# A change to a kernel

A Trainium2 kernel in Tile. Each change is traced through the code before it is run; then its result is given, and at the end why.

## The inputs

From the reference program:

~~~python
D_MODEL = 1024
BATCH = 1
SEQ = 128
DEPTH = 2
DEC_BATCH = 1
DEC_SEQ = 1024
PAST_LEN = 128
GRID_W = 64
EPS = 1e-6
D_CONV = 512
CONV_K = 31
NA_HEADS = 8
HEAD_DIM = 64
D_ATT = NA_HEADS * HEAD_DIM
NA_ROWS = 8
NA_COLS = 16
NA_QCB = 16
NA_KCB = NA_QCB + NA_COLS
ATT_SCALE = HEAD_DIM ** -0.5
Q_BLOCK = 128
D_IN_EVEN = 3 * D_CONV + 4 * D_ATT
SPLITS_EVEN = (D_CONV, 2 * D_CONV, 3 * D_CONV, 3 * D_CONV + D_ATT, 3 * D_CONV + 2 * D_ATT, 3 * D_CONV + 3 * D_ATT)
D_POOL = D_MODEL
POOL_WINDOWS = (2, 4, 8, 16)
POOL_GROUPS = 4
POOL_GD = D_POOL // POOL_GROUPS
kernel_name = 'hybrid_conv_natten_pool_diffusion_step'
_drawn_inputs = setup_inputs
def setup_inputs(seed: int = 0) -> dict:
    key = jax.random.key(seed)
    ks = jax.random.split(key, 32)
    def nrm(k, shape, s):
        return jax.random.normal(k, shape, jnp.float32) * s
    d = D_MODEL
    return {
        'x_prompt': nrm(ks[0], (BATCH, SEQ, d), 1.0),
        'x_sample': nrm(ks[1], (DEC_BATCH, DEC_SEQ, d), 1.0),
        'cache_k_0': nrm(ks[2], (DEC_BATCH, PAST_LEN, NA_HEADS, HEAD_DIM), 1.0),
        'cache_v_0': nrm(ks[3], (DEC_BATCH, PAST_LEN, NA_HEADS, HEAD_DIM), 1.0),
        'c': nrm(ks[4], (DEC_BATCH, d), 1.0),
        'c_ctx': nrm(ks[5], (d,), 1.0),
        'norm_g_0': 1.0 + nrm(ks[6], (d,), 0.02),
        'w_ada_0': nrm(ks[7], (d, 3 * d), 0.5 * d ** -0.5),
        'b_ada_0': nrm(ks[8], (3 * d,), 0.02),
        'w_in_0': nrm(ks[9], (d, D_IN_EVEN), d ** -0.5),
        'conv_w_0': nrm(ks[10], (CONV_K, D_CONV), CONV_K ** -0.5),
        'conv_b_0': nrm(ks[11], (D_CONV,), 0.01),
        'conv_ln_g_0': 1.0 + nrm(ks[12], (D_CONV,), 0.02),
        'conv_ln_b_0': nrm(ks[13], (D_CONV,), 0.01),
        'q_norm_0': 1.0 + nrm(ks[14], (HEAD_DIM,), 0.02),
        'k_norm_0': 1.0 + nrm(ks[15], (HEAD_DIM,), 0.02),
        'rpb_0': nrm(ks[16], (NA_HEADS, 2 * NA_ROWS - 1, 2 * NA_COLS - 1), 0.1),
        'w_out_0': nrm(ks[17], (D_CONV + D_ATT, d), (D_CONV + D_ATT) ** -0.5),
        'norm_g_1': 1.0 + nrm(ks[18], (d,), 0.02),
        'w_ada_1': nrm(ks[19], (d, 3 * d), 0.5 * d ** -0.5),
        'b_ada_1': nrm(ks[20], (3 * d,), 0.02),
        'w_in_1': nrm(ks[21], (d, 2 * D_POOL), d ** -0.5),
        'pool_w_1': nrm(ks[22], (POOL_GROUPS, POOL_GD, POOL_GD), POOL_GD ** -0.5),
        'pool_scale_1': 1.0 + nrm(ks[23], (D_POOL,), 0.02),
        'w_out_1': nrm(ks[24], (D_POOL, d), D_POOL ** -0.5),
    }
def setup_inputs(seed=0):
    import zlib
    import numpy as np
    out = dict(_drawn_inputs(seed))
    spreads = {}
    factors = {'cache_k_0': 7.048,
     'cache_v_0': 5.5,
     'norm_g_0': 2.836,
     'conv_b_0': 8.0,
     'conv_ln_g_0': 8.0,
     'conv_ln_b_0': 38.186,
     'q_norm_0': 8.0,
     'k_norm_0': 3.024,
     'rpb_0': 200.0,
     'norm_g_1': 8.0,
     'b_ada_1': 4.28,
     'pool_scale_1': 68.002}
    for name, (base, spread) in spreads.items():
        noise = np.random.default_rng([zlib.crc32(name.encode()), seed]).standard_normal(out[name].shape)
        drawn = base * np.exp(spread * noise) if base else spread * noise
        out[name] = jnp.asarray(drawn.astype(out[name].dtype))
    for name, factor in factors.items():
        out[name] = (out[name] * factor).astype(out[name].dtype)
    return out
~~~

## The kernel

This version passes the check below. Parts that the changes do not touch are left out, as marked.

~~~python
from collections import deque
from contextlib import ExitStack
import numpy as np
import concourse.bass as bass
import concourse.tile as tile
from concourse import mybir
from concourse.masks import make_identity
F32 = mybir.dt.float32
F32R = mybir.dt.float32r
AF = mybir.ActivationFunctionType
ALU = mybir.AluOpType
AX = mybir.AxisListType
P = 128
EPS = 1e-6
NEG = -1e30
D = 1024
G = 384
SLOT = 1536
WUNIT = 1024
V_C, V_CC, V_NG, V_BA, V_CB, V_LG, V_LB, V_PS, V_QN, V_KN = 0, 8, (16, 48), (24, 56), 80, 84, 88, 92, 100, 101
CB = (0, 8, 24, 32)
JT = (0, 1, 1, 2)
RS = ((0, 0, 0, 0, 0, 1, 2, 3), (4, 5, 6, 7, 8, 8, 8, 8))
DR0 = ((7, 6, 5, 4, 3, 3, 3, 3), (3, 3, 3, 3, 3, 2, 1, 0))
def body(tc, A, O):
    nc = tc.nc
    with ExitStack() as ctx:
        const = ctx.enter_context(tc.tile_pool(name="const", bufs=1))
        wp = ctx.enter_context(tc.tile_pool(name="wp", bufs=2))
        arena = ctx.enter_context(tc.tile_pool(name="arena", bufs=1))
        tmpp = ctx.enter_context(tc.tile_pool(name="tmpp", bufs=5))
        smp = ctx.enter_context(tc.tile_pool(name="smp", bufs=8))
        psp = ctx.enter_context(tc.tile_pool(name="psp", bufs=1, space=bass.MemoryType.PSUM))
        _body(tc, nc, A, O, const, wp, arena, tmpp, smp, psp)
def _body(tc, nc, A, O, const, wp, arena, tmpp, smp, psp):
    ve, se, gp, te, sy = nc.vector, nc.scalar, nc.gpsimd, nc.tensor, nc.sync
    uid = [0]
    def nm(s):
        uid[0] += 1
        return f"{s}_{uid[0]}"
    def slot(i, dtype=F32, name="s"):
        return arena.tile([P, SLOT], dtype, tag=f"S{i}", bufs=1, name=nm(name))
    def bank(tag):
        return psp.tile([P, 512], F32, tag=tag, bufs={"mm": 4, "tp": 2, "cv": 2}[tag], name=nm(tag))
    def tmp(name="t"):
        return tmpp.tile([P, 512], F32, tag="t", name=nm(name))
    def small(n=16, name="sm"):
        t = smp.tile([P, 16], F32, tag="sm", name=nm(name))
        return t[:, :n]
    def gr_tile(dtype=F32):
        return const.tile([P, 2048], dtype, tag="gr", name=nm("gr"))
    gr = gr_tile()
    def gtile(i):
        return gr[:, i * 512 : (i + 1) * 512]
    def f(ap):
        return ap.bitcast(F32)
    ident = const.tile([P, P], F32, name="ident")
    make_identity(nc, ident)
    mhalf = const.tile([P, 16], F32, name="mhalf")
    gp.memset(mhalf, -0.5)
    one = const.tile([P, 1], F32, name="one")
    gp.memset(one, 1.0)
    corr = {}
    for w in (2, 4, 8, 16):
        t = const.tile([P, w], F32, name=f"corr{w}")
# ... lines 66 to 71 left out
    for r0, src, n in (
        (V_C, A["c"][0], 8), (V_CC, A["c_ctx"], 8), (V_NG[0], A["norm_g_0"], 8), (V_BA[0], A["b_ada_0"], 24),
    ):
        (se if r0 == V_CC else sy).dma_start(rows[r0 : r0 + n, :P], src.rearrange("(r p) -> r p", p=P))
    XS = (12, 13, 14, 15, 17, 19, 20, 12, 13)
    def x_src(t):
        return A["x_prompt"][0] if t == 8 else A["x_sample"][0, t * P : (t + 1) * P, :]
    xt = {}
    def load_x(t):
        xt[t] = slot(XS[t], name="x")[:, :D]
        last["x"] = sy.dma_start(xt[t], x_src(t)).ins
    def rstd_of(ss, n, scale, width=1):
        r = small(width, "rstd")
        gp.tensor_scalar(r, ss, scale, EPS, ALU.mult, ALU.add)
        gp.tensor_tensor(r, r, mhalf[:, :width], ALU.pow)
        return r
    normal = set()
    def norm_x(t):
        if t in normal:
            return
        normal.add(t)
        if t not in xt:
            load_x(t)
        ss = small(1, "ss")
        se.activation(slot(18, name="junk")[:, :D], xt[t], AF.Square, accum_out=ss)
        r = rstd_of(ss, D, 1.0 / D)
        ve.tensor_scalar(xt[t], xt[t], r, None, ALU.mult)
    last = {}
# ... lines 100 to 102 left out
    V = const.tile([P, NV], F32, name="V")
    vps = bank("tp")
    te.transpose(out=vps[:, :NV0], in_=rows[:NV0, :P], identity=ident[:NV0, :NV0])
# ... lines 106 to 110 left out
    sc = const.tile([P, 8, 2], F32, name="sc")
    ve.tensor_scalar(sc.rearrange("p k c -> p c k"), cu.rearrange("p (c k) -> p c k", c=2), 0.5, None, ALU.mult)
    vq = const.tile([P, 12], F32, name="vq")
    qn8, lgh, lbh = vq[:, 0:1], vq[:, 1:5], vq[:, 5:9]
    kn = V[:, V_KN : V_KN + 1]
    convw = const.tile([P, 4, 32], F32, name="convw")
    rows2, cwn = tmp("rows2"), tmp("cwn")
    knb = const.tile([P, 64], F32, name="knb")
    late = [
        (rows2[r0 - NV0 : r0 - NV0 + n, :P], src.rearrange("(r p) -> r p", p=P))
        for r0, src, n in (
            (V_CB, A["conv_b_0"], 4), (V_NG[1], A["norm_g_1"], 8), (V_BA[1], A["b_ada_1"], 24),
            (V_LG, A["conv_ln_g_0"], 4), (V_LB, A["conv_ln_b_0"], 4), (V_PS, A["pool_scale_1"], 8),
        )
    ]
    for r0, src in ((V_QN, A["q_norm_0"]), (V_KN, A["k_norm_0"])):
# ... lines 127 to 132 left out
    def late_vectors():
        ps = bank("tp")
        te.transpose(out=ps[:, : NV - NV0], in_=rows2[: NV - NV0, :P], identity=ident[: NV - NV0, : NV - NV0])
        ve.tensor_copy(V[:, NV0:], ps[:, : NV - NV0])
        ve.tensor_scalar(qn8, V[:, V_QN : V_QN + 1], 0.125, None, ALU.mult)
        ve.tensor_scalar(lgh, V[:, V_LG : V_LG + 4], 0.5, None, ALU.mult)
        ve.tensor_scalar(lbh, V[:, V_LB : V_LB + 4], 0.5, None, ALU.mult)
        ps = bank("tp")
        for c in range(4):
            te.transpose(out=ps[:, c * 32 : c * 32 + 31], in_=cwn[:31, c * P : (c + 1) * P], identity=ident[:31, :31])
        ve.tensor_scalar(convw[:, :, :31], ps[:, :P].rearrange("p (c k) -> p c k", c=4)[:, :, :31], 0.5, None, ALU.mult)
    def split(raw, n=WUNIT):
        hi = wp.tile([P, WUNIT], F32R, tag="whi", bufs=4, name=nm("whi"))
        lo = wp.tile([P, WUNIT], F32R, tag="wlo", bufs=4, name=nm("wlo"))
        se.copy(hi[:, :n], raw[:, :n])
        ve.tensor_tensor(lo[:, :n], raw[:, :n], f(hi[:, :n]), ALU.subtract)
        return hi.rearrange("p (k c) -> p k c", c=256), lo.rearrange("p (k c) -> p k c", c=256)
    W0_AT = {1: ((0, 0),), 2: ((0, 1), (1, 0)), 3: ((1, 1),)}
    def load_raw0(c, u):
        wi = A["w_in_0"]
        mem = slot((18, 20)[c], name="raw")[:, :WUNIT] if u else None
        return load_raw([wi[:, c * P : (c + 1) * P], wi[:, 512 + c * P : 512 + (c + 1) * P]], (4 * u,), mem)[0]
    def load_raw(srcs, at=None, mem=None):
        raws = []
        nk = srcs[0].shape[0] // P if srcs else 0
        for k0 in at or range(0, nk, 4):
            n = min(4, nk - k0)
            raw = mem if mem is not None else wp.tile([P, WUNIT], F32, tag="raw", bufs=2, name=nm("raw"))
# ... lines 161 to 170 left out
    def wsl(units, part, k, c0, n):
        return units[k // 4][part][:, k % 4, c0 : c0 + n]
    def hsl(hs, part, k, g, a=0, n=G):
        return hs[g][k // 4][part][:, k % 4, a : a + n]
    def chain_ws(out, units, c0, hs, g, nk=8, ks=None):
        for k in ks or range(nk):
            for i, (a, b) in enumerate(((0, 0), (0, 1), (1, 0))):
                te.matmul(out, wsl(units, a, k, c0, P), hsl(hs, b, k, g), start=(k == 0 and i == 0), stop=(k == nk - 1 and i == 2))
    def chain_tok(out, units, hs, t):
        g, a = t // 3, (t % 3) * P
        for k in range(8):
            for i, (p, q) in enumerate(((0, 0), (0, 1), (1, 0))):
                te.matmul(out, hsl(hs, p, k, g, a, P), wsl(units, q, k, 0, 256), start=(k == 0 and i == 0), stop=(k == 7 and i == 2))
    streams, owed = [], [0.0]
    def bg(ns):
        owed[0] += ns
        i = 0
        while owed[0] > 0 and i < len(streams):
            v = next(streams[i], 0)
            if v == 0:
                del streams[i]
            elif v is None:
                i += 1
            else:
                owed[0] -= v
        owed[0] = min(owed[0], 0.0)
    def bg_until(cond):
        while streams and not cond():
            if next(streams[0], 0) == 0:
                del streams[0]
    paq, pad_ = deque(), [0.0]
    def dma_later(dst, src):
        with tc.issue_after(last["x"]):
            last["d"] = sy.dma_start(dst, src)
    def pa(ns):
        pad_[0] += ns
        while paq and pad_[0] > 0:
            cost, fn = paq.popleft()
            fn()
            pad_[0] -= cost
        if not paq:
            pad_[0] = 0.0
    SH = [const.tile([P, 8, 2], F32, name=f"SH{l}") for l in range(2)]
    SC = [const.tile([P, 8, 2], F32, name=f"SC{l}") for l in range(2)]
    gsc = [tc.dram_tile([2, D], F32, name=f"gsc{l}") for l in range(2)]
    def fin_shift(l, dst, src, k0, n):
        b = V[:, V_BA[l] + k0 : V_BA[l] + k0 + n].unsqueeze(2).broadcast_to([P, n, 2])
        ve.tensor_tensor(dst[:, k0 : k0 + n, :], src, b, ALU.add)
    def fin_scale(l, dst, src, k0, n):
        b = V[:, V_BA[l] + 8 + k0 : V_BA[l] + 8 + k0 + n].unsqueeze(2).broadcast_to([P, n, 2])
        g = V[:, V_NG[l] + k0 : V_NG[l] + k0 + n].unsqueeze(2).broadcast_to([P, n, 2])
        ve.tensor_tensor(dst[:, k0 : k0 + n, :], src, b, ALU.add)
        ve.scalar_tensor_tensor(dst[:, k0 : k0 + n, :], dst[:, k0 : k0 + n, :], 1.0, g, ALU.add, ALU.mult)
    WAS = (0, 1, 2, 3, 4, 5, 6, 7, 8, 9, 10, 11, 16, 21, 22, 23)
    ads = [const.tile([P, P], F32, name=f"ads{i}") for i in range(2)]
# ... lines 226 to 229 left out
    X_AT = {3: (3,)}
# ... lines 231 to 236 left out
        for kh in range(2):
# ... lines 238 to 258 left out
        te.transpose(out=adt[:, :98], in_=t[:98, :], identity=ident[:98, :98])
# ... lines 260 to 265 left out
        def __init__(self, ids):
            self.ids, self.i, self.j = ids, 0, 0
            self.t = None
        def w(self):
            self.i += 1
            return slot(self.ids[self.i % 2], name="wad")[:, :D].rearrange("p (k c) -> p k c", c=256)
        def acc(self):
            if self.t is None:
                self.t = [slot(i, name="ada") for i in self.ids[2:]]
            self.j += 1
            return self.t[0][:, (self.j % 2) * 512 : (self.j % 2 + 1) * 512]
        def prod(self, k):
            return self.t[1][:, (k % 2) * 512 : (k % 2 + 1) * 512]
    class TmpMem(SlotMem):
        nk = 2
        def w(self):
            return tmp("wad").rearrange("p (k c) -> p k c", c=256)
        def acc(self):
            self.j += 1
            return gtile(2 + self.j % 2)
        def prod(self, k):
            return gtile(k % 2)
    def ada_block(l, col, fin, mem):
        src = A[f"w_ada_{l}"]
        st = {}
# ... lines 291 to 303 left out
        def end():
            fin(st["acc"])
# ... lines 306 to 310 left out
    def ada_last():
        paq.append((0.0, ada_end.pop()))
    def pa_drain():
        while paq:
            paq.popleft()[1]()
    def cols_fin(l, fin, dst, k0):
        def fn(acc):
            b = bank("tp")
            t = ads[k0 // 2 % 2]
            rows4 = [(32 * (2 * i + c), acc[:, c * 256 + i * P : c * 256 + (i + 1) * P]) for i in range(2) for c in range(2)]
            for r, a in rows4:
                te.matmul(b[r : r + 1, :P], one, a, start=True, stop=True, tile_position=(0, r))
            for r, _ in rows4:
                ve.tensor_copy(t[r : r + 1, :], b[r : r + 1, :P])
            o = bank("tp")
            te.transpose(out=o[:, :97], in_=t[:97, :], identity=ident[:97, :97])
            fin(l, dst, o[:, :P].rearrange("p (i c r) -> p i c r", i=2, c=2)[:, :, :, 0], k0, 2)
        return fn
    def gate_fin(l, q, n):
        def fn(accs):
            b, r, r2 = bank("tp"), tmp("gr"), tmp("gb")
            sy.dma_start(r2[:33, :n], A[f"b_ada_{l}"][2 * D + q * n : 2 * D + (q + 1) * n].unsqueeze(0).broadcast_to([33, n]))
            ve.tensor_scalar(r2[:33, :n], r2[:33, :n], 0.5, None, ALU.mult)
            for c in range(2):
                te.matmul(b[32 * c : 32 * c + 1, :n], one, accs[c], start=True, stop=True, tile_position=(0, 32 * c))
            for c in range(2):
                p = slice(32 * c, 32 * c + 1)
                ve.scalar_tensor_tensor(r[p, :n], b[p, :n], 0.5, r2[p, :n], ALU.mult, ALU.add)
                sy.dma_start(gsc[l][c : c + 1, q * n : (q + 1) * n], r[p, :n])
        return fn
    def halves_fin(fin):
        return lambda acc: fin([acc[:, c * 256 : (c + 1) * 256] for c in range(2)])
# ... lines 343 to 362 left out
    def load_gates(l):
        gt = {}
        for c in range(2):
            for hf in range(2):
                gt[c, hf] = gtile(2 * c + hf)
                sy.dma_start(gt[c, hf], gsc[l][c : c + 1, hf * 512 : (hf + 1) * 512].broadcast_to([P, 512]))
        return gt
    def make_h(g, src, l, hs, then=None):
        for k in range(8):
            if then and k % 2 == 0:
# ... lines 373 to 385 left out
    def hslots(ids):
        return [
            tuple(slot(i, F32R, "h").rearrange("p (k t) -> p k t", t=G) for i in ids[2 * kh : 2 * kh + 2]) for kh in range(2)
        ]
    h0 = {}
    def make_h0(g, then=None):
        for t in range(3 * g, 3 * g + 3):
            norm_x(t)
        h0[g] = hslots(range(4 * g, 4 * g + 4))
        make_h(g, [xt[t] for t in range(3 * g, 3 * g + 3)], 0, h0, then)
    vs = tc.dram_tile([D, 512], F32, name="vscr")
    y0d = tc.dram_tile([9 * P, D], F32, name="y0scr")
    VP = const.tile([P, 512], F32, name="VP")
    US = (21, 22, 23)
    UW = 1198
    PIECES = {0: ((0, G, 0),), 1: ((G, G, 0),), 2: ((2 * G, 256, 0), (1024 + 15, P, 256))}
    zc, za, qkn = {}, {}, {}
    ut = {}
    def silu2(ps, out, n=G):
        th = tmp("th")
        se.activation(th[:, :n], ps, AF.Tanh, scale=0.5)
        ve.scalar_tensor_tensor(out, th[:, :n], 1.0, ps, ALU.add, ALU.mult)
    NPTS = (4, 10, 13, 14)
# ... lines 409 to 415 left out
        pr = z if k == 0 else gr[:, 1200 + (k % 2) * 400 : 1200 + (k % 2) * 400 + G]
# ... lines 417 to 424 left out
    def tap(c, g, k):
        u = ut[c]
        if k == NPTS[c]:
            accs[c, g] = bank("cv")
        z = zc[g][:, c, :]
        for off, n, o in PIECES[g]:
            src = u[:, off + k : off + k + n]
            acc = accs[c, g][:, o : o + n]
            zp = z[:, o : o + n]
            ve.scalar_tensor_tensor(
                zp if k == 30 else acc, src, convw[:, c, k : k + 1], zp if k == NPTS[c] else acc, ALU.mult, ALU.add
            )
# ... lines 437 to 454 left out
    def ln_stream():
        for g in range(3):
            for v in layer_norm(g):
                yield v
            normed.append(g)
    def layer_norm(g):
        st, bs = {}, []
        def stats_in(i):
            b = bank("tp")
            for c in range(4):
                te.transpose(out=b[:, c * P : (c + 1) * P], in_=zc[g][:, c, i * P : (i + 1) * P], identity=ident)
            bs.append(b)
        def stats(i):
            b = bs.pop(0)
            s6, mv = small(6, "bn"), small(2, "mv")
            ve.bn_stats(s6, b)
            ve.bn_aggr(mv, s6)
            r = rstd_of(mv[:, 1:2], 1, 1.0)
            mr = small(1, "mr")
            ve.tensor_scalar(mr, mv[:, 0:1], r, -1.0, ALU.mult, ALU.mult)
            y = gtile(i)
            se.activation(y, b, AF.Identity, bias=mr, scale=r)
            st[i] = y
        def act_in(c):
            b = bank("tp")
            for i in range(3):
                te.transpose(out=b[:, i * P : (i + 1) * P], in_=st[i][:, c * P : (c + 1) * P], identity=ident)
            bs.append(b)
        def act(c):
            b = bs.pop(0)
            x2 = tmp("x2")
            se.activation(x2[:, :G], b[:, :G], AF.Identity, bias=lbh[:, c : c + 1], scale=lgh[:, c : c + 1])
            th = tmp("th")
            se.activation(th[:, :G], x2[:, :G], AF.Tanh)
            ve.scalar_tensor_tensor(zc[g][:, c, :], th[:, :G], 1.0, x2[:, :G], ALU.add, ALU.mult)
# ... lines 490 to 521 left out
                    def then(k):
                        for w, pa_, pb_ in bs:
                            chain_ws(pa_[:, :G], w, 0, h0, g, ks=(k,))
                            chain_ws(pb_[:, :G], w, P, h0, g, ks=(k,))
# ... lines 526 to 541 left out
    def p_v(vb):
# ... lines 543 to 561 left out
        return fn
    def qk_at(t, pr):
        return qkn[t // 3, pr // 2][:, t % 3, (pr % 2) * 256 : (pr % 2) * 256 + 256]
    def p_qk(pr):
# ... lines 566 to 602 left out
    def p_gb(blk):
        def fn(W):
            if blk == 0:
                bg_until(lambda: len(done) >= 3)
                streams.append(ln_stream())
            for s in range(2):
                for g in range(3):
                    if g not in za:
                        za[g] = slot(21 + g, name="za").rearrange("p (k t) -> p k t", t=G)
                    b = bank("mm")
                    chain_ws(b[:, :G], W, s * P, h0, g)
                    silu2(b[:, :G], za[g][:, 2 * blk + s, :])
# ... lines 615 to 617 left out
    def p_ga(W0, W1):
        for g in range(3):
            for i in range(4):
                b = bank("mm")
                chain_ws(b[:, :G], (W0, W1)[i // 2], (i % 2) * P, h0, g)
                bg(1500)
                bg_until(lambda: len(normed) > g)
                t2 = tmp("t2")
                silu2(b[:, :G], t2[:, :G])
                z = zc[g][:, i, :]
                ve.tensor_tensor(z, z, t2[:, :G], ALU.mult)
            attention_ahead(g)
    TB = tc.dram_tile([16, 3, 8, 15, 32], F32, name="tbias")
    def bias_table():
        t = slot(16, name="neg")
        gp.memset(t[:, :1440], NEG)
        dma_later(TB.rearrange("a b c d e -> (a b) (c d e)"), t[:, :1440])
        rp = A["rpb_0"]
        cs = 3 * 8 * 15 * 32
        def fill(jt, cq, n, w0, dw, i0, di):
            dst = bass.AP(TB.tensor, TB.offset + cq * cs + jt * 3840 + w0, [[32, 120], [cs + dw, n], [1, 16]])
            src = bass.AP(rp.tensor, rp.offset + i0, [[31, 120], [di, n], [1, 16]])
            sy.dma_start(dst, src)
        fill(0, 0, 8, 0, 0, 15, -1)
        fill(0, 8, 8, 0, 1, 7, 0)
# ... lines 643 to 645 left out
    EX = tc.dram_tile([8, 16, 3, 8, 256], F32, name="texp")
    def bias_windows():
        for m in range(8):
            sy.dma_start(
                EX[m].rearrange("q j h k -> (q j h) k"),
                TB[:, :, :, 7 - m : 15 - m, :].rearrange("q j h r w -> (q j h) (r w)"),
            )
    hold = {}
    BS = ((0, 1), (8, 9))
    VS = (6, 7)
    QS = ((2, 3), (10, 11), (2, 3), (10, 11))
    KS = ((4, 5), (12, 14), (4, 5), (12, 14))
    KL = 16
    bias = {}
    def bias_init(hf):
        for e in range(2):
            bias[hf, e] = slot(BS[hf][e], name="bias").rearrange("p (j k) -> p j k", k=512)
            win = bias[hf, e][:, :, 128:512] if hf == 0 else bias[hf, e][:, :, 0:384]
            cx = bias[hf, e][:, :, 0:128] if hf == 0 else bias[hf, e][:, :, 384:512]
            (gp if hf else ve).memset(win, NEG)
            (gp if hf else ve).memset(cx, 0.0)
    def bias_load(pr, hf):
        runs = ((0, 5), (5, 6), (6, 7), (7, 8)) if hf == 0 else ((0, 1), (1, 2), (2, 3), (3, 4), (4, 8))
        for e in range(2):
            h = 2 * pr + e
            for a, b in runs:
                off = 128 + RS[0][a] * 32 if hf == 0 else (RS[1][a] - 4) * 32
                m = 7 - DR0[hf][a]
                sy.dma_start(
                    bias[hf, e][a * 16 : b * 16, :, off : off + 256],
                    EX[m : m + b - a, :, :, h, :].rearrange("m q j k -> (m q) j k"),
                )
    vwd = tc.dram_tile([4, 5, P, 512], F32, name="vwin")
    def ctx_v():
        flat = A["cache_v_0"][0].rearrange("m h d -> m (h d)")
        s = flat.rearrange("(r w) c -> r w c", r=4)
        for j in range(4):
            rot = CB[j] % 32
            if rot == 0:
                dma_later(vwd[j, 4], flat)
            else:
                d = vwd[j, 4].rearrange("(r w) c -> r w c", r=4)
                dma_later(d[:, : 32 - rot, :], s[:, rot:, :])
                dma_later(d[:, 32 - rot :, :], s[:, :rot, :])
    def v_windows():
        for j in range(4):
            sy.dma_start(
                vwd[j, 0:4].rearrange("x (r w) c -> (x r) (w c)", r=4),
                vs.rearrange("(g w) c -> g w c", w=64)[:, CB[j] : CB[j] + 32, :].rearrange("g w c -> g (w c)"),
            )
    def v_load(pr):
        vw = {}
        for jj in range(2):
            t = slot(VS[jj], name="vw")[:, :1280].rearrange("p (x c) -> p x c", c=P)
            sy.dma_start(t, vwd[2 * jj : 2 * jj + 2, :, :, pr * P : (pr + 1) * P].rearrange("j x m c -> m (j x) c"))
            for j in range(2):
                vw[2 * jj + j] = [t[:, 5 * j + x, :] for x in range(5)]
        return vw
    qkT = {}
    H = (slice(0, 64), slice(64, 128))
    def prep(pr):
        qs = [slot(i, F32R, "q")[:, :D] for i in QS[pr]]
        qc = tmp("qc")
        qp, ck = qc[:, 0 : 2 * P], qc[:, 2 * P : 3 * P]
        last["ck"] = sy.dma_start(ck, A["cache_k_0"][0].rearrange("m h d -> m (h d)")[:, pr * P : (pr + 1) * P]).ins
        banks = []
        for t0 in (0, 4, 8):
            b = bank("mm")
            for t in range(t0, min(9, t0 + 4)):
                o = b[:, (t - t0) * P : (t - t0 + 1) * P]
                if t < 8:
                    r = 2 * (t - t0)
                    o = b.rearrange("p (j r c) -> p r j c", j=4, c=16)[:, r : r + 2, :, :]
                te.transpose(out=o, in_=qk_at(t, pr)[:, 0:P], identity=ident)
            if t0 < 8:
                raw = tmp("qr")
                se.activation(raw, b, AF.Copy, scale=qn8)
                for e in range(2):
                    a = qs[e][H[e], t0 * P : t0 * P + 512]
                    gp.tensor_scalar(a, raw[H[e]], 1.0, 0.0, ALU.mult, ALU.add)
                    ve.tensor_tensor(qs[e][H[1 - e], t0 * P : t0 * P + 512], raw[H[e]], f(a), ALU.subtract)
            else:
                se.activation(qp[:, :P], b[:, :P], AF.Copy, scale=qn8)
        for t0 in (0, 4, 8):
            b = bank("mm")
            for t in range(t0, min(9, t0 + 4)):
                te.transpose(out=b[:, (t - t0) * P : (t - t0 + 1) * P], in_=qk_at(t, pr)[:, P : 2 * P], identity=ident)
            if t0 == 8:
                te.transpose(out=b[:, P : 2 * P], in_=ck, identity=ident)
            banks.append(b)
        ks = [slot(i, F32R, "k") for i in KS[pr]]
        kl = slot(KL, F32R, "kl") if pr % 2 else klg[0][:, :SLOT]
        b2 = banks[2]
        for i in range(2):
            raw = tmp("kr")
            se.activation(raw, banks[i], AF.Copy, scale=kn)
            o = slice(256 + i * 512, 768 + i * 512)
            for e in range(2):
                gp.tensor_scalar(ks[e][H[e], o], raw[H[e]], 1.0, 0.0, ALU.mult, ALU.add)
                ve.tensor_tensor(kl[H[e], o], raw[H[e]], f(ks[e][H[e], o]), ALU.subtract)
        raw = tmp("cr")
        se.copy(raw[:, :P], b2[:, P : 2 * P])
        cx = raw[:, :P].rearrange("p (r w) -> p r w", w=32).unsqueeze(2).broadcast_to([P, 4, 2, 32])
        for e in range(2):
            h = H[e]
            for o in (0, 1280):
                hv = ks[e][h, o : o + 256].rearrange("p (r a w) -> p r a w", a=2, w=32)
                lv = kl[h, o : o + 256].rearrange("p (r a w) -> p r a w", a=2, w=32)
                gp.tensor_scalar(hv, cx[h], 1.0, 0.0, ALU.mult, ALU.add)
                ve.tensor_tensor(lv, cx[h], f(hv), ALU.subtract)
            gp.dma_start(ks[e][H[1 - e], :], ks[e][h, :])
        se.activation(qp[:, P : 2 * P], b2[:, :P], AF.Copy, scale=kn)
        qkT[pr] = (qs, ks, kl, qp)
    def softmax_rows(p, ps, bias_ap, n):
        st = small(4, "st")
        if bias_ap is not None:
            ve.tensor_tensor_reduce(out=p, in0=ps, in1=bias_ap, scale=1.0, scalar=-3e38, op0=ALU.add, op1=ALU.max, accum_out=st[:, 0:1])
            src = p
        else:
            ve.tensor_reduce(st[:, 0:1], ps, AX.X, ALU.max)
            src = ps
        ve.tensor_scalar(st[:, 1:2], st[:, 0:1], -1.0, None, ALU.mult)
        se.activation(p, src, AF.Exp, bias=st[:, 1:2], accum_out=st[:, 2:3])
        ve.reciprocal(st[:, 3:4], st[:, 2:3])
        gp.tensor_scalar(p, p, st[:, 3:4], 0.0, ALU.mult, ALU.add)
    def za_tok(c, a, n):
        out = []
        while n > 0:
            g = a // G
            m = min(n, (g + 1) * G - a)
            out.append((za[g][:, c, a - g * G : a - g * G + m], m))
            a, n = a + m, n - m
        return out
    klg = []
    def attn_tile(pr, hf, j, vw):
        qs, ks, kl, qp = qkT[pr]
        pts, bs = [], [bank("mm"), bank("mm")]
        o = 0 if hf == 0 else 512
        qo = slice(hf * 512 + j * P, hf * 512 + (j + 1) * P)
        for i in range(2):
            for e in range(2):
                h = slice(0, P) if i == 0 else H[e]
                kv = (kl if i else ks[e])[h, o : o + 1024].rearrange("p (r c) -> p r c", c=64)[:, :, CB[j] : CB[j] + 32]
                te.matmul(bs[e].rearrange("p (r c) -> p r c", c=32), qs[e][h, qo], kv, start=(i == 0), stop=(i == 1))
        p2 = wp.tile([P, 2, 512], F32, tag="whi", bufs=4, name=nm("p"))
        pt = wp.tile([P, 2, 512], F32, tag="wlo", bufs=4, name=nm("pt"))
        st = small(8, "st")
        for e in range(2):
            ve.tensor_tensor_reduce(
                out=p2[:, e, :], in0=bs[e], in1=bias[hf, e][:, JT[j], :], scale=-1.0, scalar=3e38, op0=ALU.add, op1=ALU.min,
                accum_out=st[:, e : e + 1],
            )
            se.activation(p2[:, e, :], p2[:, e, :], AF.Exp, bias=st[:, e : e + 1], scale=-1.0, accum_out=st[:, 2 + e : 3 + e])
            ve.reciprocal(st[:, 4 + e : 5 + e], st[:, 2 + e : 3 + e])
            gp.tensor_scalar(p2[:, e, :], p2[:, e, :], st[:, 4 + e : 5 + e], 0.0, ALU.mult, ALU.add)
            tb = bank("tp")
            for i in range(4):
                te.transpose(out=tb[:, i * P : (i + 1) * P], in_=p2[:, e, i * P : (i + 1) * P], identity=ident)
            se.copy(pt[:, e, :], tb)
            pts.append(pt[:, e, :])
        ob = bank("cv")
        order = (4, 0, 1, 2) if hf == 0 else (1, 2, 3, 4)
        for i, x in enumerate(order):
            for e in range(2):
                te.matmul(
                    ob[64 * e : 64 * e + 64, :P], vw[j][x][:, 64 * e : 64 * e + 64], pts[e][:, i * P : (i + 1) * P],
                    start=(i == 0), stop=(i == 3),
                )
        r = 0
        for zp, m in za_tok(pr, hf * 512, 512):
            nr = m // 64
            zv = zp.rearrange("p (r c) -> p r c", c=64)[:, :, 16 * j : 16 * j + 16]
            ve.tensor_tensor(zv, ob[:, r * 16 : (r + nr) * 16].rearrange("p (r c) -> p r c", c=16), zv, ALU.mult)
            r += nr
    def attn_prompt(pr):
        qp = qkT[pr][3]
        pts = []
        for e in range(2):
            b = bank("mm")
            te.matmul(b[:, :P], qp[64 * e : 64 * e + 64, :P], qp[64 * e : 64 * e + 64, P : 2 * P], start=True, stop=True)
            p = wp.tile([P, WUNIT], F32, tag="whi", bufs=4, name=nm("p"))
            softmax_rows(p[:, :P], b[:, :P], None, P)
            tb = bank("tp")
            te.transpose(out=tb[:, :P], in_=p[:, :P], identity=ident)
            pt = wp.tile([P, WUNIT], F32, tag="wlo", bufs=4, name=nm("pt"))
            se.copy(pt[:, :P], tb[:, :P])
            pts.append(pt)
        ob = bank("cv")
        for e in range(2):
            te.matmul(ob[64 * e : 64 * e + 64, :P], VP[:, pr * P + 64 * e : pr * P + 64 * e + 64], pts[e][:, :P], start=True, stop=True)
        zv = za[2][:, pr, 256:384]
        ve.tensor_tensor(zv, ob[:, :P], zv, ALU.mult)
    def attention_ahead(g):
        if g == 0:
            pa_drain()
            klg.append(gr_tile(F32R))
            bias_init(0)
            bias_load(0, 0)
        elif g == 1:
            prep(0)
            with tc.issue_after(last["ck"]):
                hold["V"] = v_load(0)
        else:
            bias_init(1)
            bias_load(0, 1)
    def attention():
        nonlocal gr
        vw = hold["V"]
        for pr in range(4):
            attn_prompt(pr)
            for hf in range(2):
                for j in range(4):
                    attn_tile(pr, hf, j, vw)
                    if hf == 0 and j == 3 and pr < 3:
                        bias_load(pr + 1, 0)
                    if hf == 1 and j == 0 and pr < 3:
                        prep(pr + 1)
            if pr == 2:
                hold["R"] = load_right(0, (13, 15, 17, 2, 3, 4))
            if pr < 3:
                bias_load(pr + 1, 1)
                vw = v_load(pr + 1)
        gr = gr_tile()
    def load_right(l, ids):
        hi = [slot(i, F32R, "wrh").rearrange("p (k c) -> p k c", c=512) for i in ids[:3]]
        lo = [slot(i, F32R, "wrl").rearrange("p (k c) -> p k c", c=512) for i in ids[3:]]
        for k0 in range(0, 8, 2):
            raw = wp.tile([P, WUNIT], F32, tag="raw", bufs=2, name=nm("raw"))
            rv = raw.rearrange("p (k c) -> p k c", c=512)
            sy.dma_start(rv, A[f"w_out_{l}"][k0 * P : (k0 + 2) * P, 512:1024].rearrange("(k p) c -> p k c", p=P))
            for k in (k0, k0 + 1):
                if k % 2:
                    se.copy(hi[k // 3][:, k % 3, :], rv[:, k - k0, :])
                else:
                    gp.tensor_scalar(hi[k // 3][:, k % 3, :], rv[:, k - k0, :], 1.0, 0.0, ALU.mult, ALU.add)
                ve.tensor_tensor(lo[k // 3][:, k % 3, :], rv[:, k - k0, :], f(hi[k // 3][:, k % 3, :]), ALU.subtract)
        return hi, lo
    def zsplit(zt, t, ids):
        g, a = t // 3, (t % 3) * P
        hi, lo = (slot(i, F32R, "zs")[:, :D].rearrange("p (k t) -> p k t", t=P) for i in ids)
        for kh in range(2):
            src = zt[g, kh][:, :, a : a + P]
            se.copy(hi[:, 4 * kh : 4 * kh + 4, :], src)
            ve.tensor_tensor(lo[:, 4 * kh : 4 * kh + 4, :], src, f(hi[:, 4 * kh : 4 * kh + 4, :]), ALU.subtract)
        return hi, lo
    def out_left(zs, WL, blks=(0, 1)):
        b = bank("mm")
        for blk in blks:
            for k in range(8):
                for i, (p, q) in enumerate(((0, 0), (0, 1), (1, 0))):
                    te.matmul(
                        b[:, blk * 256 : (blk + 1) * 256], zs[p][:, k, :], wsl(WL[blk], q, k, 0, 256),
                        start=(k == 0 and i == 0), stop=(k == 7 and i == 2),
                    )
        return b
    def out_right(zs, WR):
        b = bank("mm")
        for k in range(8):
            for i, (p, q) in enumerate(((0, 0), (0, 1), (1, 0))):
                te.matmul(b, zs[p][:, k, :], WR[q][k // 3][:, k % 3, :], start=(k == 0 and i == 0), stop=(k == 7 and i == 2))
        return b
    def add_gated(y, b, hf, gate):
        t = tmp("og")
        ve.tensor_tensor(t, b, gate, ALU.mult)
        yv = y[:, hf * 512 : (hf + 1) * 512]
        gp.tensor_tensor(yv, yv, t, ALU.add)
    h1 = {}
    H1S = ((10, 11, 12, 14), (18, 21, 19, 22), (13, 15, 17, 16))
    def out0(WL, WR, gate):
        zt = {(g, kh): (zc, za)[kh][g] for g in range(3) for kh in range(2)}
        xn = []
        for t in range(9):
# ... lines 918 to 958 left out
    UPS = (0, 1)
    DS = ((2, 3), (6, 7))
    z1, dd = {}, {}
    PU0, PU1, PUW = 8, 8 + 1024 + 8, 8 + 1024 + 8 + 128 + 8
    SEG = ((0, PU0, G, 0, 1, 0), (1, PU0 + G, G, 0, 0, 0), (2, PU0 + 2 * G, 256, 0, 0, 1), (2, PU1, P, 256, 1, 1))
    def p_u(gi_):
# ... lines 965 to 989 left out
        return fn
    def pool_stream(u, hi, lo, w):
        for seg in SEG:
            pool_seg(u, seg, hi, lo, w)
            yield 1000.0 + 500 * w.bit_length()
    def pool_seg(u, seg, hi, lo, w):
        g, x0, n, o, first, last = seg
        src, s0 = u, 0
# ... lines 998 to 1021 left out
        def fn(W):
            for s in range(2):
                k = 2 * gi_ + s
                for g in range(3):
                    if (g, k // 4) not in z1:
                        z1[g, k // 4] = slot(Z1S[g][k // 4], name="z1").rearrange("p (k t) -> p k t", t=G)
                    b = bank("mm")
                    chain_ws(b[:, :G], W, s * P, h1, g)
                    silu2(b[:, :G], z1[g, k // 4][:, k % 4, :])
                    bg(3500)
                    pa(3000)
# ... lines 1033 to 1056 left out
    for pr in range(4):
        items.append(([wi0[:, 1536 + pr * P : 1536 + (pr + 1) * P], wi0[:, 2048 + pr * P : 2048 + (pr + 1) * P]], p_qk(pr)))
    for blk in range(2):
        items.append(([wi0[:, 3072 + blk * 256 : 3072 + (blk + 1) * 256]], p_gb(blk)))
    def keep(key, then=None):
        def fn(W):
            hold[key] = W
            if then:
                then()
        return fn
# ... lines 1067 to 1071 left out
    def go_out0():
        gate = load_gates(0)
        out0((hold["L0"], hold["L1"]), hold["R"], gate)
# ... lines 1075 to 1080 left out
    def go_out1():
        pa_drain()
        WR = load_right(1, (10, 11, 12, 14, 18, 21))
        gate = load_gates(1)
        out1((hold["L0"], hold["L1"]), WR, gate, z1)
    items.append(([A["w_out_1"][:, 256:512]], keep("L1", go_out1)))
    mem0 = SlotMem((12, 14, 15, 13))
    def ada_setup():
        for q in range(4):
            ada_block(1, q * 256, cols_fin(1, fin_shift, SH[1], 2 * q), mem0)
        for q in range(4):
            ada_block(1, D + q * 256, cols_fin(1, fin_scale, SC[1], 2 * q), mem0)
        ada_last()
    ada_setup()
    gstream = gate_stream(0)
    def bg_gate():
        for _ in gstream:
            pass
        if gstream in streams:
            streams.remove(gstream)
# ... lines 1101 to 1103 left out
    def ensure(i_split, i_raw):
        for j in range(len(items)):
            if j <= i_raw and j not in raws:
                raws[j] = load_raw(items[j][0])
            if j <= i_split and j not in units:
                units[j] = [split(*r) for r in raws[j]]
# ... lines 1110 to 1121 left out
_INS = ['x_prompt', 'x_sample', 'cache_k_0', 'cache_v_0', 'c', 'c_ctx', 'norm_g_0', 'w_ada_0', 'b_ada_0',
        'w_in_0', 'conv_w_0', 'conv_b_0', 'conv_ln_g_0', 'conv_ln_b_0', 'q_norm_0', 'k_norm_0', 'rpb_0',
        'w_out_0', 'norm_g_1', 'w_ada_1', 'b_ada_1', 'w_in_1', 'pool_w_1', 'pool_scale_1', 'w_out_1']
_OUTS = [(1, 128, 1024), (1, 1024, 1024), (1, 128, 8, 64), (1, 128, 8, 64)]
def kernel(**inputs):
# ... lines 1127 to 1131 left out
    for name in _INS:
        a = _np.ascontiguousarray(inputs[name])
        arrays[f"in_{name}"] = a
        a_in[name] = nc.dram_tensor(f"in_{name}", a.shape, mybir.dt.from_np(a.dtype), kind="ExternalInput").ap()
    for i, shape in enumerate(_OUTS):
        a_out.append(nc.dram_tensor(f"out_{i}", shape, mybir.dt.float32, kind="ExternalOutput").ap())
# ... lines 1138 to 1142 left out
~~~

## The check

Each version is built for the chip and then run in the instruction-level simulator with its race detector on. The run must end, and the outputs must be finite and agree with the reference within bounds. A version can fail by a data race, a semaphore race, a deadlock, NaN or inf, wrong values, a read of memory that it has not written, or a refusal by the build. The simulator fills memory that was never written with NaN and refuses most reads of bytes that still belong to an earlier tile. Tile gives a tile its slot at its first write; tiles of one tag take their slots in the order in which the code first writes them, while other ready work may be reordered; a deadlock over slots is found when the kernel is built. The race detector takes semaphore waits and drains, with what follows from them, as order. Queue order serves between TensorE's matmuls and transposes, except in the row-tile case below; on another engine it does not order a compute instruction's write after an earlier compute instruction's read, whatever the distance. It also counts as data races, when nothing orders them, two engines on one PSUM bank and 32-partition quadrant, reads included; two matmuls from different row tiles of one tiling mode into one bank and quadrant; and two Pool instructions in which different Q7 cores both read or both write the same 16 partitions, the cores being counted from each operand's start partition. A wait on an engine's compute instruction covers its earlier compute instructions. Most reads of SBUF or PSUM bytes last written under another tensor's name are refused, padding included.

## Change 1, to the kernel above

~~~diff
--- before.py
+++ after.py
@@ -652,10 +652,9 @@
             )
     hold = {}
     BS = ((0, 1), (8, 9))
-    VS = (6, 7)
-    QS = ((2, 3), (10, 11), (2, 3), (10, 11))
-    KS = ((4, 5), (12, 14), (4, 5), (12, 14))
-    KL = 16
+    QS = ((2, 3), (10, 11))
+    KS = ((4, 5), (None, 12))
+    VS = ((6, 7), (14, 16))
     bias = {}
     def bias_init(hf):
         for e in range(2):
@@ -696,7 +695,7 @@
     def v_load(pr):
         vw = {}
         for jj in range(2):
-            t = slot(VS[jj], name="vw")[:, :1280].rearrange("p (x c) -> p x c", c=P)
+            t = slot(VS[pr % 2][jj], name="vw")[:, :1280].rearrange("p (x c) -> p x c", c=P)
             sy.dma_start(t, vwd[2 * jj : 2 * jj + 2, :, :, pr * P : (pr + 1) * P].rearrange("j x m c -> m (j x) c"))
             for j in range(2):
                 vw[2 * jj + j] = [t[:, 5 * j + x, :] for x in range(5)]
@@ -704,68 +703,51 @@
     qkT = {}
     H = (slice(0, 64), slice(64, 128))
     def prep(pr):
-        qs = [slot(i, F32R, "q")[:, :D] for i in QS[pr]]
-        qc = tmp("qc")
-        qp, ck = qc[:, 0 : 2 * P], qc[:, 2 * P : 3 * P]
-        last["ck"] = sy.dma_start(ck, A["cache_k_0"][0].rearrange("m h d -> m (h d)")[:, pr * P : (pr + 1) * P]).ins
-        banks = []
-        for t0 in (0, 4, 8):
-            b = bank("mm")
-            for t in range(t0, min(9, t0 + 4)):
-                o = b[:, (t - t0) * P : (t - t0 + 1) * P]
-                if t < 8:
-                    r = 2 * (t - t0)
-                    o = b.rearrange("p (j r c) -> p r j c", j=4, c=16)[:, r : r + 2, :, :]
-                te.transpose(out=o, in_=qk_at(t, pr)[:, 0:P], identity=ident)
-            if t0 < 8:
-                raw = tmp("qr")
-                se.activation(raw, b, AF.Copy, scale=qn8)
-                for e in range(2):
-                    a = qs[e][H[e], t0 * P : t0 * P + 512]
-                    gp.tensor_scalar(a, raw[H[e]], 1.0, 0.0, ALU.mult, ALU.add)
-                    ve.tensor_tensor(qs[e][H[1 - e], t0 * P : t0 * P + 512], raw[H[e]], f(a), ALU.subtract)
-            else:
-                se.activation(qp[:, :P], b[:, :P], AF.Copy, scale=qn8)
-        for t0 in (0, 4, 8):
-            b = bank("mm")
-            for t in range(t0, min(9, t0 + 4)):
-                te.transpose(out=b[:, (t - t0) * P : (t - t0 + 1) * P], in_=qk_at(t, pr)[:, P : 2 * P], identity=ident)
-            if t0 == 8:
-                te.transpose(out=b[:, P : 2 * P], in_=ck, identity=ident)
-            banks.append(b)
-        ks = [slot(i, F32R, "k") for i in KS[pr]]
-        kl = slot(KL, F32R, "kl") if pr % 2 else klg[0][:, :SLOT]
-        b2 = banks[2]
-        for i in range(2):
-            raw = tmp("kr")
-            se.activation(raw, banks[i], AF.Copy, scale=kn)
+        st = {}
+        def two_parts(b, hi, lo, sc_):
+            se.activation(hi, b, AF.Copy, scale=sc_)
+            ve.scalar_tensor_tensor(lo, b, sc_, f(hi), ALU.mult, ALU.subtract)
+        def q_half(i):
+            if i == 0:
+                st["q"] = [slot(x, F32R, "q")[:, :D] for x in QS[pr % 2]]
+            b = bank("tp")
+            for t in range(4):
+                o = b.rearrange("p (j r c) -> p r j c", j=4, c=16)[:, 2 * t : 2 * t + 2, :, :]
+                te.transpose(out=o, in_=qk_at(4 * i + t, pr)[:, 0:P], identity=ident)
+            o = slice(i * 512, (i + 1) * 512)
+            two_parts(b, st["q"][0][:, o], st["q"][1][:, o], qn8)
+        def k_half(i):
+            if i == 0:
+                st["k"] = [slot(x, F32R, "k") if x is not None else gr_tile(F32R)[:, :SLOT] for x in KS[pr % 2]]
+            b = bank("tp")
+            for t in range(4):
+                te.transpose(out=b[:, t * P : (t + 1) * P], in_=qk_at(4 * i + t, pr)[:, P : 2 * P], identity=ident)
             o = slice(256 + i * 512, 768 + i * 512)
-            for e in range(2):
-                gp.tensor_scalar(ks[e][H[e], o], raw[H[e]], 1.0, 0.0, ALU.mult, ALU.add)
-                ve.tensor_tensor(kl[H[e], o], raw[H[e]], f(ks[e][H[e], o]), ALU.subtract)
-        raw = tmp("cr")
-        se.copy(raw[:, :P], b2[:, P : 2 * P])
-        cx = raw[:, :P].rearrange("p (r w) -> p r w", w=32).unsqueeze(2).broadcast_to([P, 4, 2, 32])
-        for e in range(2):
-            h = H[e]
-            for o in (0, 1280):
-                hv = ks[e][h, o : o + 256].rearrange("p (r a w) -> p r a w", a=2, w=32)
-                lv = kl[h, o : o + 256].rearrange("p (r a w) -> p r a w", a=2, w=32)
-                gp.tensor_scalar(hv, cx[h], 1.0, 0.0, ALU.mult, ALU.add)
-                ve.tensor_tensor(lv, cx[h], f(hv), ALU.subtract)
-            gp.dma_start(ks[e][H[1 - e], :], ks[e][h, :])
-        se.activation(qp[:, P : 2 * P], b2[:, :P], AF.Copy, scale=kn)
-        qkT[pr] = (qs, ks, kl, qp)
+            two_parts(b, st["k"][0][:, o], st["k"][1][:, o], kn)
+        def rest():
+            qc = tmp("qc")
+            ck = qc[:, 2 * P : 3 * P]
+            last["ck"] = sy.dma_start(ck, A["cache_k_0"][0].rearrange("m h d -> m (h d)")[:, pr * P : (pr + 1) * P]).ins
+            b = bank("tp")
+            te.transpose(out=b[:, 0:P], in_=qk_at(8, pr)[:, 0:P], identity=ident)
+            te.transpose(out=b[:, P : 2 * P], in_=qk_at(8, pr)[:, P : 2 * P], identity=ident)
+            te.transpose(out=b[:, 2 * P : 3 * P], in_=ck, identity=ident)
+            se.activation(qc[:, 0:P], b[:, 0:P], AF.Copy, scale=qn8)
+            se.activation(qc[:, P : 2 * P], b[:, P : 2 * P], AF.Copy, scale=kn)
+            cx = b[:, 2 * P : 3 * P].rearrange("p (r w) -> p r w", w=32).unsqueeze(2).broadcast_to([P, 4, 2, 32])
+            kh, kl = st["k"]
+            hv, lv = (x[:, 0:256].rearrange("p (r a w) -> p r a w", a=2, w=32) for x in (kh, kl))
+            se.copy(hv, cx)
+            ve.tensor_tensor(lv, cx, f(hv), ALU.subtract)
+            for x in (kh, kl):
+                gp.tensor_scalar(x[:, 1280:1536], f(x[:, 0:256]), 1.0, 0.0, ALU.mult, ALU.add)
+            qkT[pr] = (*st["q"], kh, kl, qc[:, : 2 * P])
+        return [lambda: q_half(0), lambda: q_half(1), lambda: k_half(0), lambda: k_half(1), rest]
     def softmax_rows(p, ps, bias_ap, n):
         st = small(4, "st")
-        if bias_ap is not None:
-            ve.tensor_tensor_reduce(out=p, in0=ps, in1=bias_ap, scale=1.0, scalar=-3e38, op0=ALU.add, op1=ALU.max, accum_out=st[:, 0:1])
-            src = p
-        else:
-            ve.tensor_reduce(st[:, 0:1], ps, AX.X, ALU.max)
-            src = ps
+        ve.tensor_reduce(st[:, 0:1], ps, AX.X, ALU.max)
         ve.tensor_scalar(st[:, 1:2], st[:, 0:1], -1.0, None, ALU.mult)
-        se.activation(p, src, AF.Exp, bias=st[:, 1:2], accum_out=st[:, 2:3])
+        se.activation(p, ps, AF.Exp, bias=st[:, 1:2], accum_out=st[:, 2:3])
         ve.reciprocal(st[:, 3:4], st[:, 2:3])
         gp.tensor_scalar(p, p, st[:, 3:4], 0.0, ALU.mult, ALU.add)
     def za_tok(c, a, n):
@@ -776,49 +758,60 @@
             out.append((za[g][:, c, a - g * G : a - g * G + m], m))
             a, n = a + m, n - m
         return out
-    klg = []
-    def attn_tile(pr, hf, j, vw):
-        qs, ks, kl, qp = qkT[pr]
-        pts, bs = [], [bank("mm"), bank("mm")]
+    def scores(pr, hf, j0):
+        qh, ql, kh, kl, _ = qkT[pr]
         o = 0 if hf == 0 else 512
-        qo = slice(hf * 512 + j * P, hf * 512 + (j + 1) * P)
+        ps = []
+        for j in (j0, j0 + 1):
+            bs = [bank("mm"), bank("mm")]
+            qo = slice(hf * 512 + j * P, hf * 512 + (j + 1) * P)
+            for i, (q, k) in enumerate(((qh, kh), (qh, kl), (ql, kh))):
+                for e in range(2):
+                    kv = k[H[e], o : o + 1024].rearrange("p (r c) -> p r c", c=64)[:, :, CB[j] : CB[j] + 32]
+                    te.matmul(bs[e].rearrange("p (r c) -> p r c", c=32), q[H[e], qo], kv, start=(i == 0), stop=(i == 2))
+            p2 = wp.tile([P, 2, 512], F32, tag="whi", bufs=4, name=nm("p"))
+            st = small(8, "st")
+            for e in range(2):
+                ve.tensor_tensor_reduce(
+                    out=p2[:, e, :], in0=bs[e], in1=bias[hf, e][:, JT[j], :], scale=-1.0, scalar=3e38, op0=ALU.add, op1=ALU.min,
+                    accum_out=st[:, e : e + 1],
+                )
+                se.activation(p2[:, e, :], p2[:, e, :], AF.Exp, bias=st[:, e : e + 1], scale=-1.0, accum_out=st[:, 2 + e : 3 + e])
+                ve.reciprocal(st[:, 4 + e : 5 + e], st[:, 2 + e : 3 + e])
+                gp.tensor_scalar(p2[:, e, :], p2[:, e, :], st[:, 4 + e : 5 + e], 0.0, ALU.mult, ALU.add)
+            ps.append(p2)
+        return ps
+    def values(pr, hf, j0, ps, vw):
+        pts = []
         for i in range(2):
+            pt = wp.tile([P, 2, 512], F32, tag="wlo", bufs=4, name=nm("pt"))
             for e in range(2):
-                h = slice(0, P) if i == 0 else H[e]
-                kv = (kl if i else ks[e])[h, o : o + 1024].rearrange("p (r c) -> p r c", c=64)[:, :, CB[j] : CB[j] + 32]
-                te.matmul(bs[e].rearrange("p (r c) -> p r c", c=32), qs[e][h, qo], kv, start=(i == 0), stop=(i == 1))
-        p2 = wp.tile([P, 2, 512], F32, tag="whi", bufs=4, name=nm("p"))
-        pt = wp.tile([P, 2, 512], F32, tag="wlo", bufs=4, name=nm("pt"))
-        st = small(8, "st")
-        for e in range(2):
-            ve.tensor_tensor_reduce(
-                out=p2[:, e, :], in0=bs[e], in1=bias[hf, e][:, JT[j], :], scale=-1.0, scalar=3e38, op0=ALU.add, op1=ALU.min,
-                accum_out=st[:, e : e + 1],
-            )
-            se.activation(p2[:, e, :], p2[:, e, :], AF.Exp, bias=st[:, e : e + 1], scale=-1.0, accum_out=st[:, 2 + e : 3 + e])
-            ve.reciprocal(st[:, 4 + e : 5 + e], st[:, 2 + e : 3 + e])
-            gp.tensor_scalar(p2[:, e, :], p2[:, e, :], st[:, 4 + e : 5 + e], 0.0, ALU.mult, ALU.add)
-            tb = bank("tp")
-            for i in range(4):
-                te.transpose(out=tb[:, i * P : (i + 1) * P], in_=p2[:, e, i * P : (i + 1) * P], identity=ident)
-            se.copy(pt[:, e, :], tb)
-            pts.append(pt[:, e, :])
+                tb = bank("cv" if (i, e) == (1, 0) else "tp")
+                for x in range(4):
+                    te.transpose(out=tb[:, x * P : (x + 1) * P], in_=ps[i][:, e, x * P : (x + 1) * P], identity=ident)
+                if (i, e) == (1, 1):
+                    ve.tensor_copy(pt[:, e, :], tb)
+                else:
+                    se.copy(pt[:, e, :], tb)
+            pts.append(pt)
         ob = bank("cv")
         order = (4, 0, 1, 2) if hf == 0 else (1, 2, 3, 4)
-        for i, x in enumerate(order):
-            for e in range(2):
-                te.matmul(
-                    ob[64 * e : 64 * e + 64, :P], vw[j][x][:, 64 * e : 64 * e + 64], pts[e][:, i * P : (i + 1) * P],
-                    start=(i == 0), stop=(i == 3),
-                )
+        for i in range(2):
+            for n, x in enumerate(order):
+                for e in range(2):
+                    te.matmul(
+                        ob[64 * e : 64 * e + 64, i * P : (i + 1) * P], vw[j0 + i][x][:, 64 * e : 64 * e + 64],
+                        pts[i][:, e, n * P : (n + 1) * P], start=(n == 0), stop=(n == 3),
+                    )
         r = 0
         for zp, m in za_tok(pr, hf * 512, 512):
             nr = m // 64
-            zv = zp.rearrange("p (r c) -> p r c", c=64)[:, :, 16 * j : 16 * j + 16]
-            ve.tensor_tensor(zv, ob[:, r * 16 : (r + nr) * 16].rearrange("p (r c) -> p r c", c=16), zv, ALU.mult)
+            zv = zp.rearrange("p (r c) -> p r c", c=64)[:, :, 16 * j0 : 16 * j0 + 32].rearrange("p r (j c) -> p r j c", j=2)
+            ov = ob[:, : 2 * P].rearrange("p (j r c) -> p r j c", j=2, c=16)[:, r : r + nr, :, :]
+            ve.tensor_tensor(zv, ov, zv, ALU.mult)
             r += nr
     def attn_prompt(pr):
-        qp = qkT[pr][3]
+        qp = qkT[pr][4]
         pts = []
         for e in range(2):
             b = bank("mm")
@@ -838,11 +831,11 @@
     def attention_ahead(g):
         if g == 0:
             pa_drain()
-            klg.append(gr_tile(F32R))
             bias_init(0)
             bias_load(0, 0)
         elif g == 1:
-            prep(0)
+            for piece in prep(0):
+                piece()
             with tc.issue_after(last["ck"]):
                 hold["V"] = v_load(0)
         else:
@@ -850,21 +843,27 @@
             bias_load(0, 1)
     def attention():
         nonlocal gr
-        vw = hold["V"]
-        for pr in range(4):
-            attn_prompt(pr)
-            for hf in range(2):
-                for j in range(4):
-                    attn_tile(pr, hf, j, vw)
-                    if hf == 0 and j == 3 and pr < 3:
-                        bias_load(pr + 1, 0)
-                    if hf == 1 and j == 0 and pr < 3:
-                        prep(pr + 1)
-            if pr == 2:
-                hold["R"] = load_right(0, (13, 15, 17, 2, 3, 4))
-            if pr < 3:
-                bias_load(pr + 1, 1)
-                vw = v_load(pr + 1)
+        steps = [(pr, hf, j0) for pr in range(4) for hf in range(2) for j0 in (0, 2)]
+        vw = {0: hold["V"]}
+        pieces = []
+        sc_ = {0: scores(*steps[0])}
+        for s, (pr, hf, j0) in enumerate(steps):
+            i = s % 4
+            if i == 0 and pr < 3:
+                pieces = prep(pr + 1)
+            if s + 1 < len(steps):
+                sc_[s + 1] = scores(*steps[s + 1])
+                if pr < 3 and i in (0, 2):
+                    bias_load(pr + 1, hf)
+            for piece in pieces[2 * i : 2 * i + 2]:
+                piece()
+            values(pr, hf, j0, sc_.pop(s), vw[pr])
+            if i == 2 and pr < 3:
+                vw[pr + 1] = v_load(pr + 1)
+            if i == 3:
+                attn_prompt(pr)
+                if pr == 2:
+                    hold["R"] = load_right(0, (13, 15, 17, 2, 3, 4))
         gr = gr_tile()
     def load_right(l, ids):
         hi = [slot(i, F32R, "wrh").rearrange("p (k c) -> p k c", c=512) for i in ids[:3]]
~~~

### Trace

1. The hunks, in order.
 - Constants: `QS`, `KS` and `VS` become two-way tables indexed by `pr % 2`. `KL` goes, and `None` in `KS` means a `gr` tile.
 - `v_load`: slots 6/7 or 14/16.
 - `prep`: now returns five closures. They use `tp` banks instead of `mm`, hold q and k as hi/lo pairs, and drop the `gp.dma_start` replication.
 - `softmax_rows`: the bias branch is removed.
 - `attn_tile` is split into `scores` (4 `mm` banks, 2 `whi`) and `values` (2 `wlo`, `tp`/`cv` banks, one `ob` for two j).
 - `attn_prompt`: index 4. `klg` is gone.
 - `attention_ahead(1)` runs all the closures.
 - `attention`: a 16-step pipeline with scores one step ahead.

2. Do the q/k parts hold the right values? `two_parts` writes hi = b·scale on ScalarE as F32R, then `lo = b*sc_ - f(hi)` on VectorE. That instruction has one PSUM tensor, one SBUF tensor and a pointer scalar, so the limit of one PSUM tensor input is kept. `scores` sums qh·kh, qh·kl and ql·kh. All three use rows `H[e]` on both operands, so K is 64. The old form packed two of these terms in 128 rows; the product is the same.

3. Do the context columns line up? `hv` covers columns 0:256 as (r, a, w), and `se.copy(hv, cx)` repeats each row of 32 over `a`, as before. Columns 1280:1536 come from a GpSimd copy of SBUF 0:256, with no PSUM operand. `k_half(0)` writes 256:768 and `k_half(1)` writes 768:1280. All 1536 columns are written before `scores` reads them.

4. PSUM in `scores`: e=0 and e=1 are different row tiles, but they write `bs[0]` and `bs[1]`, separate banks, each opened by its own start. In `values`, `ob` runs i=0 to its stop for both e before i=1 starts. The second start clears the bank's bits in those quadrants, not the data, and group i=0 takes no further matmul. The Trainium skill's page on PSUM gives exactly that: only bits are cleared, over the bank and the written quadrants. No sum is lost.

5. Output layout: `ov` is `(j r c)` with j stride 128 and r stride 16. The q transposes place each j block at j·128 with r·16+c inside. `zv` takes columns 16·j0 to 16·j0+32 as (j, c). For hf=0, `za_tok` yields 384 then 128 tokens, nr = 6 then 2, so r covers 0..5 and 6..7. Consistent.

6. Bias order: at s=0 `scores(0,0,2)` is written before `bias_load(1,0)`; at s=2 `scores(0,1,2)` comes before `bias_load(1,1)`. The next pair's scores, at s=3, come after both. Right data.

7. Slots for the first pairs. `prep(0)` uses 2,3 and 4,5. At s=0 `prep(1)` takes 10,11, and at s=1 the `gr` tile and 12. `v_load(1)` at s=2 takes 14,16. `prep(2)` at s=4 takes 2,3, whose last read is `scores(3)`, written at s=2. `v_load(2)` at s=6 takes 6,7, last read by `values` at s=3. At s=8 `prep(3)` takes 10,11, whose last read is `scores(7)` at s=6; at s=9 it takes `gr` and 12, also past. `load_right` at s=11 takes 2,3,4, last read by `scores(11)` at s=10. It also takes 13,15,17, which are assigned in unseen lines.

8. When is the next pair's `qkT` ready? Pieces `[0:2]` run at i=0, `[2:4]` at i=1 and `[4:6]`, which is `rest`, at i=2. `scores` of the next pair runs at i=3. For pairs 1, 2 and 3 the key exists in time.

9. The last trip: what is `pieces` at s=12, pr=3? The only assignment in the loop is `if i == 0 and pr < 3: pieces = prep(pr + 1)`. At s=8 it became `prep(3)`'s list. At s=12 the condition is false and the list is neither cleared nor consumed, because slicing removes nothing. The line `for piece in pieces[2 * i : 2 * i + 2]: piece()` has no guard on pr. So at s=12 `q_half(0)` and `q_half(1)` of pair 3 run again, at s=13 both `k_half`, and at s=14 `rest`.

10. Is the rerun harmless? `q_half(0)` executes `st["q"] = [slot(x, F32R, "q")[:, :D] for x in QS[1]]`, which makes new tiles in S10 and S11, each with bufs=1. The tuple `qkT[3]` was built at s=10 by `rest` and still holds the old tiles. After s=12 it is read by `scores(14)`, written at s=13, and `scores(15)`, written at the start of s=14 before the repeated `rest`. The old S10 tile is therefore not released until the matmuls of `scores(15)` are done.

11. What holds on to what? At s=12 the repeated `q_half(0)` and `q_half(1)` take two `tp` tiles, which is all the tag has. The first is released only after `two_parts`, whose `se.activation(hi, ...)` is the first write of the new S10 tile. That write waits for `scores(15)`.

12. Could `scores(15)` run first, by reordering? Its four `mm` banks are those of `scores(14)`, freed by the `tensor_tensor_reduce` into `p2`. Those `p2` tiles are `whi`, bufs=4. `scores(12)` holds two until `values(12)` transposes them, and `scores(13)` holds two until `values(13)`. `attn_prompt(2)`'s `whi` tiles come earlier and drain. So `scores(14)` cannot get a `whi` slot before `values(12)`.

13. `values(12)` begins with `tb = bank("tp")`, first written after the two repeated `tp` tiles in the order of that tag. It needs one of them released, and the second waits as the first does: its `two_parts` writes the same new S10 tile. The circle: `values(12)` → repeated `tp` tile → new S10 → `scores(15)` → `mm` banks of `scores(14)` → `whi` → `values(12)`. Reordering other ready work does not open it, since each link is a slot or data dependence. No line resets the list.

14. Remaining places: `softmax_rows` is only called with None, so the removed branch is unused. `attn_prompt` reads index 4, the `qc` slice. In `values`, `cv` supplies one transpose bank and `ob`, 2 of 2. The `gr` tile for `prep(1)` is first written after the layer norm's use; unseen users of `gr` are not guessed at. Pool widths do not grow.

15. Weighing: arithmetic, layout, banks and bias order all close. The stale `pieces` list in the last pair is certain on every schedule, and it asks for single-buffer slots whose present tiles are read later, while holding both `tp` banks. The build's slot allocation should find the cycle before anything runs. The forecast is a deadlock.

Verdict before the run: it deadlocks (chance of passing: 4 in 100).

### Result

The version deadlocked.

~~~text
DeadlockException: Deadlock detected!
Tile raw_848_6418 (needed by I-6419, InstDMACopy from kernel.py::874) is waiting for a slot of tag 'raw' of pool 'wp' (bufs=2); all of that tag's slots are held by raw_846_6406, raw_847_6412.
Tile wrh_840_6400 (needed by I-6408, InstTensorScalarPtr from kernel.py::879) is waiting for a slot of tag 'S13' of pool 'arena' (bufs=1); all of that tag's slots are held by qk_359_3503.
Tile wrh_841_6401 (needed by I-6416, InstTensorCopy from kernel.py::877) is waiting for a slot of tag 'S15' of pool 'arena' (bufs=1); all of that tag's slots are held by qk_364_3582.
Tile y_994_7193 (needed by I-7194, InstDMACopy from kernel.py::918) is waiting for a slot of tag 'S9' of pool 'arena' (bufs=1); all of that tag's slots are held by bias_582_5091.
Tile y_962_7025 (needed by I-7026, InstDMACopy from kernel.py::918) is waiting for a slot of tag 'S8' of pool 'arena' (bufs=1); all of that tag's slots are held by bias_581_5088.
Tile zs_963_7027 (needed by I-7029, InstTensorCopy from kernel.py::887) is waiting for a slot of tag 'S5' of pool 'arena' (bufs=1); all of that tag's slots are held by zs_939_6827.
Tile zs_940_6828 (needed by I-6830, InstTensorTensor from kernel.py::888) is waiting for a slot of tag 'S16' of pool 'arena' (bufs=1); all of that tag's slots are held by vw_813_6287.
Tile zs_995_7195 (needed by I-7197, InstTensorCopy from kernel.py::887) is waiting for a slot of tag 'S6' of pool 'arena' (bufs=1); all of that tag's slots are held by zs_951_6927.
Tile tp_863_6483 (needed by I-6484, InstMatmult from kernel.py::791) is waiting for a slot of tag 'tp' of pool 'psp' (bufs=2); all of that tag's slots are held by tp_860_6468, tp_861_6475.
Tile y_1006_7293 (needed by I-7294, InstDMACopy from kernel.py::918) is waiting for a slot of tag 'S0' of pool 'arena' (bufs=1); all of that tag's slots are held by y_938_6825.
[cut]
~~~

## Trying a fix

Steps 9 to 13 found it: `tp_860` and `tp_861` are the two repeated `q_half` banks, holding both slots that `tp_863` in `values` awaits. The stale closures likely keep `qk_359` in `S13` too, ahead of `wrh_840`. The message is cut. `pieces` must become empty at pair 3.

~~~diff
--- before.py
+++ after.py
@@ -850,6 +850,6 @@
         for s, (pr, hf, j0) in enumerate(steps):
             i = s % 4
-            if i == 0 and pr < 3:
-                pieces = prep(pr + 1)
+            if i == 0:
+                pieces = prep(pr + 1) if pr < 3 else []
             if s + 1 < len(steps):
                 sc_[s + 1] = scores(*steps[s + 1])
~~~

With an empty list at s=12, no closure runs twice: `values` gets its `tp` banks, slots 10 and 11 keep pair 3's tiles, and the last reads of the qk tiles fall at s=10, before `load_right`. Pairs 0 to 2 are unchanged. The remaining risk is a fault that the build stop hid, such as a race or an unseen holder of `gr`, 14 or 16; the printed counts close, so a pass is likelier. Chance of passing: 86 in 100.

The patched version passed the check.

The run confirms that emptying the list ends the deadlock: the build completes, the simulator run passes, though the patched version was not run on a chip. The patch cures the fault and gives up no part of the change, no overlap, and adds no order. That the stale closures kept `qk_359` in `S13` was given only as likely; the pass agrees but does not test that link alone. No second printed place needs mending.

## Why change 1 failed

Tile gives a tile its slot at its first write, and the tiles of one tag are first written in the order of the code; the check's description says both. That a slot stays held until the tile's last accessor is done is how Tile releases tiles. A repeated closure therefore asks for new slots while the tiles it replaces still have readers.

Before the change, `prep(pr + 1)` stood directly under `pr < 3` and ran whole in one call, so nothing was left over for the last pair.

On a chip. The build stops while the instructions are being ordered, so no program exists and nothing reaches a chip.

The trace in hindsight. The forecast was right, and by the real cause. Step 9 decided it, finding the stale `pieces`; steps 10 to 13 closed the circle. The counts behind them hold when redone: 16 steps, two `tp` banks, four `mm` banks per `scores` call, four `whi` slots held by `scores(12)` and `scores(13)`.

Step 7 left S13, S15 and S17 to unseen lines. The message settles that S13 and S15 hold `qk` tiles; the trace did not count them among the things that the rerun likely keeps alive. The visible part of the message names the `tp` link of the circle; the links through S10 and `whi` rest on the code. The patched version passed, so no other fault of this check lay behind the deadlock.

To carry over. When work is cut into a list of closures consumed by slices inside a software-pipelined loop, run the last outer trip by hand and check that the list is emptied there or that its use is guarded. If it is not, count which single-buffer slots and shared banks the repeated closures take while their old tiles still have readers.
